# A change to a kernel

A Trainium2 kernel in Tile. Each change is traced through the code before it is run; then its result is given, and at the end why.

## The inputs

From the reference program:

~~~python
D_MODEL = 1024
BATCH = 1
SEQ = 512
DEPTH = 1
MIX_WIDTH = D_MODEL
NSA_WIDTH = MIX_WIDTH // 2
NSA_HEAD_DIM = 64
NSA_HEADS = NSA_WIDTH // NSA_HEAD_DIM
NSA_KV_HEADS = 2
NSA_GROUP = NSA_HEADS // NSA_KV_HEADS
NSA_KV_WIDTH = NSA_KV_HEADS * NSA_HEAD_DIM
CMP_STRIDE = 16
CMP_BLOCK = 2 * CMP_STRIDE
CMP_HIDDEN = 4 * NSA_HEAD_DIM
SEL_BLOCK = 64
N_SELECT = 16
WINDOW = 512
Q_BLOCK = 128
FORCED_SCORE = 1.0e4
MLSTM_WIDTH = MIX_WIDTH - NSA_WIDTH
MLSTM_HEADS = 4
MLSTM_V_DIM = MLSTM_WIDTH // MLSTM_HEADS
MLSTM_QK_DIM = MLSTM_V_DIM // 2
MLSTM_QK_WIDTH = MLSTM_HEADS * MLSTM_QK_DIM
MLSTM_CHUNK = 64
CONV_WIDTH = 4
REL_BUCKETS = 32
REL_MAX_DISTANCE = 128
MEM_TOKENS = 256
XATTN_HEADS = 4
XATTN_HEAD_DIM = D_MODEL // XATTN_HEADS
D_FF = -(-8 * D_MODEL // (3 * 256)) * 256
NORM_EPS = 1e-6
NEG_INF = -1.0e30
IN_WIDTH = sum(IN_SIZES)
IN_OFFSETS = tuple(int(o) for o in np.cumsum(IN_SIZES)[:-1])
DEPTH_2 = 2
N_A = DEPTH_2 // 2
N_B = DEPTH_2 - N_A
N_HEADS = 16
def setup_inputs(seed=0):
    out = dict(first_inputs(seed))
    for name, value in second_inputs(seed + 1).items():
        if name != "x":
            out[name + "_2"] = value
    return out
def setup_inputs(seed=0):
    import zlib
    import numpy as np
    out = dict(_drawn_inputs(seed))
    spreads = {}
    factors = {'cmp_pos_k': 8.0,
     'cmp_pos_v': 6.615,
     'conv_b': 5.522,
     'mlstm_norm': 3.57,
     'mix_norm_post': 3.404,
     'xattn_norm_pre': 4.263,
     'mem_norm': 2.747,
     'xattn_norm_post': 4.194,
     'ffn_norm_pre': 3.757,
     'ffn_norm_post': 5.925,
     'ffn1_norm_2': 8.0,
     'mix_norm_2': 8.0,
     'ffn2_norm_2': 8.0,
     'conv_b_pw1_2': 59.51,
     'conv_b_dw_2': 53.205,
     'conv_ln_g_2': 45.592,
     'conv_ln_b_2': 64.0,
     'conv_b_pw2_2': 61.584,
     'kv_norm_2': 26.468,
     'final_norm_2': 8.698}
    for name, (base, spread) in spreads.items():
        noise = np.random.default_rng([zlib.crc32(name.encode()), seed]).standard_normal(out[name].shape)
        drawn = base * np.exp(spread * noise) if base else spread * noise
        out[name] = __import__('jax').numpy.asarray(drawn.astype(out[name].dtype))
    for name, factor in factors.items():
        out[name] = (out[name] * factor).astype(out[name].dtype)
    return out
~~~

## The kernel

This version passes the check below. Parts that the changes do not touch are left out, as marked.

~~~python
import math
from contextlib import ExitStack
import numpy as np
import concourse.bass as bass
import concourse.tile as tile
from concourse import mybir
from concourse._compat import with_exitstack
F32 = mybir.dt.float32
F32R = mybir.dt.float32r
AF = mybir.ActivationFunctionType
ALU = mybir.AluOpType
P = 128
S = 512
D = 1024
KT = D // P
NT = S // P
DFF = 2816
FT = DFF // P
FH = FT // 2
MEM = 256
NEG = -1.0e30
FLOOR = 1.0e29
NSA_H = 8
BUCKETS = 32
CMP_N = 31
BW = 640
WB = (3, 4)
LAG = 3
XORDER = "Q0 Q1 Q2 P3 Q3 P4 S0 P5 S1 V0 Q4 Q5 P6 S2 V1 Q6 P7 Q7 S3 V2 V3"
WHOLE = slice(0, S)
HALVES = (slice(0, S // 2), slice(S // 2, S))
VECS = [
    ("mix_norm_pre", 8), ("mix_norm_post", 8), ("xattn_norm_pre", 8), ("mem_norm", 8),
    ("xattn_norm_post", 8), ("ffn_norm_pre", 8), ("ffn_norm_post", 8),
    ("ffn1_norm_0", 8), ("ffn1_norm_1", 8), ("mix_norm_0", 8), ("mix_norm_1", 8),
# ... lines 36 to 44 left out
VW = _o
@with_exitstack
def kernel_body(ctx: ExitStack, tc: tile.TileContext, t: dict, out: bass.AP, stop=None):
    nc = tc.nc
    const = ctx.enter_context(tc.tile_pool(name="const", bufs=1))
    act_p = ctx.enter_context(tc.tile_pool(name="act_p", bufs=1))
    wp = ctx.enter_context(tc.tile_pool(name="wp", bufs=3))
    dramp = ctx.enter_context(tc.tile_pool(name="dramp", bufs=1, space=bass.MemoryType.DRAM))
    uid = [0]
    def nm(s):
        uid[0] += 1
        return f"{s}_{uid[0]}"
    psum = ctx.enter_context(tc.tile_pool(name="psum", bufs=1, space=bass.MemoryType.PSUM))
    banks = {"mm": 2, "sc": 3, "tr": 2, "po": 1}
    turn = {"mm": ["mm", "tr", "mm", "tr", "po"], "at": ["sc"]}
    def ps_tile(tag):
        return psum.tile([P, 512], F32, tag=tag, bufs=banks[tag], name=nm(tag))
    def next_tile(kind):
        turn[kind].append(turn[kind].pop(0))
        return ps_tile(turn[kind][-1])
    def mm_tile():
        return next_tile("mm")
    def at_tile():
        return next_tile("at")
    def f32(ap):
        return ap.bitcast(F32)
    nhalf = const.tile([P, 4], F32, name="nhalf")
    nc.gpsimd.memset(nhalf, -0.5)
    nc.scalar.activation(const.tile([P, 4], F32, name="warm0"), nhalf, AF.Copy)
    vec = const.tile([P, VW], F32, name="vec")
    nc.scalar.dma_start(vec, t["vecs"])
    def load_x():
        xa = act_p.tile([P, KT, S], F32, name=nm("x"), tag="x")
        return xa, [xa[:, j] for j in range(KT)]
# ... lines 79 to 81 left out
    for j in range(KT):
        nc.sync.dma_start(x[j], t["xT"][j * P : (j + 1) * P, :])
        if j == KT - 2:
            w_next.append(wp.tile([P, D], F32, tag="wraw", bufs=WB[0], name="w_next"))
            nc.sync.dma_start(w_next[0], t["w_in_f"][1])
        if j == 0:
            w_first = wp.tile([P, D], F32, tag="wraw", bufs=WB[0], name="w_first")
# ... lines 89 to 91 left out
    ident = const.tile([P, P], F32, name="ident")
    nc.sync.dma_start(ident, t["ident"])
    tri = const.tile([P, P], F32, name="tri")
    nc.sync.dma_start(tri, t["tri"])
    t_strict = const.tile([P, P], F32, name="t_strict")
    nc.sync.dma_start(t_strict, t["tri_strict"])
    ones = const.tile([P, P], F32, name="ones")
    nc.vector.memset(ones, 1.0)
    def v(name, j):
        o = VOFF[name] + j
        return vec[:, o : o + 1]
# ... lines 103 to 116 left out
    def load_w(ap, width, raw=None, pieces=1, hp=1):
        if raw is None:
            raw = wp.tile([P, width], F32, tag="wraw", bufs=WB[0], name=nm("wraw"))
            nc.sync.dma_start(raw, ap)
        hi = wp.tile([P, width], F32R, tag="whi", bufs=WB[1], name=nm("whi"))
        lo = wp.tile([P, width], F32R, tag="wlo", bufs=WB[1], name=nm("wlo"))
        split(raw, hi, lo, pieces=pieces, hp=hp)
        return hi, lo
    def mm3(ps, lh, ll, rh, rl, start, stop):
        nc.tensor.matmul(ps, lh, rh, start=start, stop=False)
        nc.tensor.matmul(ps, lh, rl, start=False, stop=False)
        nc.tensor.matmul(ps, ll, rh, start=False, stop=stop)
    chain = []
    pe_order = ExitStack()
    def tick():
        if chain:
            chain[0][0] -= 1
            if chain[0][0] == 0:
                chain.pop(0)[1]()
    def order_pe():
        pe_order.enter_context(tc.manual_schedule(engines={mybir.EngineType.PE}))
    def free_pe():
        while chain:
            chain.pop(0)[1]()
        pe_order.close()
    def proj(ps, w, xs, ts=WHOLE):
        projs([(ps, w)], xs, ts)
    def projs(sets, xs, ts):
        for k in range(KT):
            sl = slice(k * P, (k + 1) * P)
            for ps, (hi, lo) in sets:
                mm3(ps[:, ts], hi[:, sl], lo[:, sl], xs[k][0][:, ts], xs[k][1][:, ts], k == 0, k == KT - 1)
                tick()
    def square_acc(src, j, state, ts=WHOLE, apart=False, eng=nc.gpsimd):
        if j == KT - 1 and apart:
            if "last" not in state:
                state["last"] = act_p.tile([P, S], F32, tag="sqlast", name=nm("sqlast"))
            nc.scalar.activation(state["last"][:, ts], src[:, ts], AF.Square)
            return
        sq = act_p.tile([P, S], F32, tag="sq", bufs=2, name=nm("sq"))
        nc.scalar.activation(sq[:, ts], src[:, ts], AF.Square)
        if j == 0:
            state["first"] = sq
        elif j == 1:
            state["acc"] = act_p.tile([P, S], F32, tag="sqacc", name=nm("sqacc"))
            eng.tensor_tensor(state["acc"][:, ts], state["first"][:, ts], sq[:, ts], ALU.add)
        else:
            eng.tensor_tensor(state["acc"][:, ts], state["acc"][:, ts], sq[:, ts], ALU.add)
    def inv_rms(state, eps=1e-6, ts=WHOLE, psum_only=False):
        if not state:
            for j in range(KT):
                square_acc(x[j], j, state, eng=nc.vector)
        sums = rms_sums(state, eps, ts)
        rt, pb = rms_rows(sums, ts)
        if psum_only:
            return rt, pb
        rb = act_p.tile([P, S], F32, tag="rb", bufs=2, name=nm("rb"))[:, : ts.stop - ts.start]
        nc.vector.tensor_copy(rb, pb)
        return rt, rb
    def rms_sums(state, eps, ts):
        n = (ts.stop - ts.start) // P
        pr = at_tile()
        accs = [state[k] for k in ("acc", "last") if k in state]
        for a, acc in enumerate(accs):
            for i in range(n):
                c = ts.start + i * P
                nc.tensor.matmul(pr[:, 4 * a + i : 4 * a + i + 1], acc[:, c : c + P], ones[:, 0:1], start=True, stop=True)
        ms = act_p.tile([P, 4], F32, tag="ms", bufs=2, name=nm("ms"))
        nc.vector.tensor_scalar(ms[:, :n], pr[:, :n], 1.0 / D, eps, ALU.mult, ALU.add)
        if len(accs) == 2:
            nc.vector.scalar_tensor_tensor(ms[:, :n], pr[:, 4 : 4 + n], 1.0 / D, ms[:, :n], ALU.mult, ALU.add)
        rt = act_p.tile([P, 4], F32, tag="rt", bufs=3, name=nm("rt"))
        nc.gpsimd.tensor_tensor(rt[:, :n], ms[:, :n], nhalf[:, :n], ALU.pow)
        return rt
    def rms_rows(rt, ts):
        n = (ts.stop - ts.start) // P
        pb = at_tile()
        for i in range(n):
            nc.tensor.transpose(pb[:, i * P : (i + 1) * P], rt[:, i : i + 1].to_broadcast([P, P]), ident)
        return rt, pb[:, : n * P]
    def split_x(j, gname):
        h = act_p.tile([P, S], F32R, tag=f"xh{j}", name=nm(f"xh{j}"))
        lo = act_p.tile([P, S], F32R, tag=f"xl{j}", name=nm(f"xl{j}"))
        split(x[j], h, lo, v(gname, j))
        return h, lo
    def post_norm_add(y, state, nxt):
        st2, xs = {}, []
        for j in range(KT):
            xs.append([act_p.tile([P, S], F32R, tag=f"x{q}{j}", name=nm(f"x{q}{j}")) for q in "hl"])
        def step(ts):
            sums = []
            def finish():
                _, rb = rms_rows(sums[0], ts)
                with tc.manual_schedule(engines={mybir.EngineType.DVE}):
                    for i in range(KT + LAG):
                        if i < KT:
                            nc.vector.tensor_tensor(y[i][:, ts], y[i][:, ts], rb, ALU.mult)
                            nc.gpsimd.tensor_tensor(x[i][:, ts], x[i][:, ts], y[i][:, ts], ALU.add)
                        if i >= LAG:
                            j = i - LAG
                            split(x[j][:, ts], xs[j][0][:, ts], xs[j][1][:, ts], v(nxt, j))
            chain.append([5, lambda: sums.append(rms_sums(state, 1e-6, ts))])
            chain.append([5, finish])
        return xs, st2, step
    def ffn(fp, xs, st, wg, wu, wd, out_cb, head=0, tail=0, step=None):
        r = []
        def up(p, pg, pu):
            if not r:
                r.append(inv_rms(st)[1])
            rb = r[0]
            gr = fp.tile([P, S], F32, tag="gr", bufs=2, name=nm("gr"))
            nc.vector.tensor_tensor(gr, pg, rb, ALU.mult)
            nc.scalar.activation(gr, gr, AF.Silu)
            su = fp.tile([P, S], F32, tag="su", bufs=2, name=nm("su"))
            nc.vector.tensor_tensor(su, pu, rb, ALU.mult)
            nc.vector.tensor_tensor(su, su, gr, ALU.mult)
            hh = fp.tile([P, S], F32R, tag=f"hh{p}", name=nm("hh"))
            hl = fp.tile([P, S], F32R, tag=f"hl{p}", name=nm("hl"))
            split(su, hh, hl)
            return hh, hl
        def down(half, n, ws, pd, h, ts=WHOLE):
            for k in range(FH):
                hi, lo = ws[k // 6]
                sl = slice(k % 6 * P, (k % 6 + 1) * P)
                mm3(pd[:, ts], hi[:, sl], lo[:, sl], h[k][0][:, ts], h[k][1][:, ts], k == 0, k == FH - 1)
                tick()
        for half in range(2):
            h = []
            nh = 0 if half else head
            ws = [[load_w(w[n], D, pieces=4) for w in (wg, wu)] for n in range(nh)]
            pss = [(mm_tile(), at_tile()) for n in range(nh)]
            for ts in HALVES:
                for n in range(nh):
                    projs(list(zip(pss[n], ws[n])), xs, ts)
            free_pe()
            for p in range(FH):
                n = half * FH + p
                if p < nh:
                    pg, pu = pss[p]
                else:
                    g = load_w(wg[n], D)
                    u = load_w(wu[n], D)
                    pg = mm_tile()
                    proj(pg, g, xs)
                    pu = at_tile()
                    proj(pu, u, xs)
                h.append(up(p, pg, pu))
            def load_down(n):
                return [load_w(wd[half, n][:, a * P : b * P], (b - a) * P) for a, b in ((0, 6), (6, FH))]
            nt = tail if half else 0
            for n in range(KT - nt):
                pd = mm_tile() if n % 2 else at_tile()
                down(half, n, load_down(n), pd, h)
                out_cb(half, n, pd, WHOLE)
            ws = {n: load_down(n) for n in range(KT - nt, KT)}
            pds = {n: mm_tile() if n % 2 else at_tile() for n in ws}
            if nt:
                order_pe()
            for ts in HALVES:
                for n in ws:
                    down(half, n, ws[n], pds[n], h, ts)
                    out_cb(half, n, pds[n], ts)
                if nt and step:
                    step(ts)
    def linear_out(xs, w, cb, tail=0, step=None):
        for n in range(KT - tail):
            wt = load_w(w[n], D)
            ps = mm_tile() if n % 2 else at_tile()
            proj(ps, wt, xs)
            cb(n, ps, WHOLE)
        ws = {n: load_w(w[n], D) for n in range(KT - tail, KT)}
        pss = {n: mm_tile() if n % 2 else at_tile() for n in ws}
        if tail:
            order_pe()
        for ts in HALVES:
            for n in ws:
                proj(pss[n], ws[n], xs, ts)
                cb(n, pss[n], ts)
            if step:
                step(ts)
    def dump():
        for j in range(KT):
            nc.sync.dma_start(out[j * P : (j + 1) * P, :], x[j])
    def open_pool(name, side, **kw):
        st_ = ExitStack()
        return st_, st_.enter_context(tc.tile_pool(name=name, bufs=1, side=side, **kw))
    raw0 = []
    xs, st = [], {}
    for j in range(KT):
        xs.append(split_x(j, "mix_norm_pre"))
        if j == 0:
            raw0.append(load_w(None, D, w_first, 2, 2))
    yn_s, yn = open_pool("yn", "left")
    ml_s, mp = open_pool("ml", "left")
    na_s, na = open_pool("na", "right")
    cmp_s, cq = open_pool("cq", "right")
    def feat(i):
        w = raw0.pop() if raw0 else load_w(t["w_in_f"][i], D, w_next.pop() if w_next else None, 2, 2)
        ps = mm_tile()
        proj(ps, w, xs)
        return ps
    cmpx = {}
    first = [feat(0), feat(1)]
    wide = load_w(t["w_in_f"][2], D)
    with tc.issue_after(last_hi[0].ins):
        for j in range(KT):
            square_acc(x[j], j, st, apart=True, eng=nc.vector)
    bq = cq
    relb = bq.tile([BUCKETS + 1, NSA_H], F32, name="relb")
    nc.vector.memset(relb[BUCKETS : BUCKETS + 1, :], NEG)
    nc.sync.dma_start(relb[0:BUCKETS, :], t["rel_bias_T"])
    onehot = bq.tile([P, 1024], F32, tag="Xh", name="onehot")[0 : BUCKETS + 1, 0:BW]
    nc.sync.dma_start(onehot, t["onehot"])
    flip = bq.tile([P, 2, 64], F32, tag="hidT", name="flip").rearrange("p a b -> p (a b)")
    nc.sync.dma_start(flip, t["flip"])
    urow = bq.tile([P, 1024], F32, tag="Xl", name="urow")[0:NSA_H, 0:BW]
    for c in range(2):
        pb = at_tile()
        sl = slice(c * 320, (c + 1) * 320)
        nc.tensor.matmul(pb[:NSA_H, :320], relb, onehot[:, sl], start=True, stop=True)
        nc.scalar.activation(urow[:, sl], pb[:NSA_H, :320], AF.Copy)
    uscr = dramp.tile([NSA_H, BW], F32, name="uscr")
    nc.scalar.dma_start(uscr, urow)
    got = []
    order_pe()
    chain.append([3, lambda: got.append(rms_sums(st, 1e-6, WHOLE))])
    chain.append([5, lambda: got.append(rms_rows(got[0], WHOLE)[1])])
    raw0.append(wide)
# ... lines 345 to 349 left out
    rb = act_p.tile([P, S], F32, tag="rb", bufs=2, name=nm("rb"))
    nc.vector.tensor_copy(rb, got[1])
    for ps, nme in zip(first, ("kc", "vc")):
        X = cq.tile([P, 2, 544], F32, name=f"X{nme}")
# ... lines 354 to 360 left out
    gsum = mp.tile([P, S], F32, name="gsum")
    nc.vector.tensor_tensor(gsum, ps, rb, ALU.mult)
    gsig = cq.tile([32, S], F32, name="gsig")
    nc.scalar.activation(gsig, gsum[0:32], AF.Sigmoid)
    _, T = load_x()
    def bias_tile(h):
        b = uscr[h : h + 1, 0:1]
        tf = mp.tile([P, 516], F32, tag=f"smo{h % 4}", name=nm("tf"))[:, :S]
        nc.scalar.dma_start(tf, bass.AP(tensor=b.tensor, offset=b.offset, ap=[[1, P], [1, S]]))
        pf = at_tile()
        nc.tensor.matmul(pf, flip, tf, start=True, stop=True)
        nc.scalar.activation(T[h], pf, AF.Copy, scale=-1.0)
    kz = {}
    for bi, br in enumerate(("slc", "win")):
        ps = feat(3 + bi) if bi else raw4
        for kv in range(2):
            z = na.tile([P, S], F32, name=f"kz_{br}{kv}")
# ... lines 378 to 382 left out
    kcz = na.tile([P, P], F32, name="kcz")
    nc.gpsimd.memset(kcz, 0.0)
    vbd = na.tile([P, P], F32, name="vbd")
    nc.gpsimd.memset(vbd, 0.0)
    w2 = cq.tile([P, 2, 2, P], F32, name="w2")
    nc.sync.dma_start(w2, t["cmp_w2"])
    def cmp_hidden(which, nme):
        X = cmpx[nme]
        Xp = cq.tile([P, 16, 2, 32], F32, tag="Xp", name=nm("Xp"))
        po = VOFF["pos_k" if which == 0 else "pos_v"]
# ... lines 393 to 397 left out
        Xh = cq.tile([P, 16, 64], F32R, tag="Xh", name=nm("Xh"))
        Xl = cq.tile([P, 16, 64], F32R, tag="Xl", name=nm("Xl"))
        split(Xp.rearrange("p a b c -> p a (b c)"), Xh, Xl)
        ph = at_tile()
        for c in range(4):
            hi, lo = load_w(t["cmp_w1"][which, c], 1024)
# ... lines 404 to 409 left out
    def cmp_out(which, ph):
        hid = cq.tile([64, 256], F32, tag="hid", name=nm("hid"))
        nc.scalar.activation(hid, ph[:64, :256], AF.Silu)
        pt = at_tile()
        for i in range(2):
            nc.tensor.transpose(pt[:, i * 64 : (i + 1) * 64], hid[:, i * P : (i + 1) * P], ident[0:64, 0:64])
        hidT = cq.tile([P, 2, 64], F32, tag="hidT", name=nm("hidT"))
        nc.vector.tensor_copy(hidT, pt[:, 0:128].rearrange("p (i c) -> p i c", i=2))
        pc = at_tile()
        if which == 0:
            for i in range(2):
# ... lines 421 to 431 left out
    for p in range(4):
        ps = feat(5 + p)
        q = na.tile([P, S], F32, name=f"qn{p}")
# ... lines 435 to 440 left out
    ig = act_p.tile([P, S], F32, tag="sq", bufs=2, name="ig")[0:4]
    fg = act_p.tile([P, S], F32, tag="sq", bufs=2, name="fg")[0:4]
# ... lines 443 to 445 left out
    ab = act_p.tile([P, S], F32, tag="sqacc", name="ab")[0:4]
# ... lines 447 to 450 left out
    Fc = act_p.tile([P, S], F32, tag="rb", bufs=2, name="Fc")[0:4]
    nc.vector.tensor_tensor_scan(Fc, ones[0:4, 0:1].to_broadcast([4, S]), fg, 0.0, ALU.mult, ALU.add)
    nc.vector.tensor_tensor(ig, ig, Fc, ALU.subtract)
    nM = act_p.tile([P, S], F32, tag="sqlast", name="nM")
# ... lines 455 to 457 left out
    nc.vector.tensor_tensor(fg, nM[0:4], Fc, ALU.subtract)
    pg = at_tile()
    for i in range(NT):
        nc.tensor.transpose(pg[:, i * 8 : i * 8 + 4], ig[:, i * P : (i + 1) * P], ident[0:4, 0:4])
        nc.tensor.transpose(pg[:, i * 8 + 4 : i * 8 + 8], fg[:, i * P : (i + 1) * P], ident[0:4, 0:4])
    Gt = mp.tile([P, NT, 4], F32, name="Gt")
    emt = mp.tile([P, NT, 4], F32, name="emt")
# ... lines 465 to 467 left out
    gtok = na.tile([P, NT, 24], F32, name="gtok")
    pg = at_tile()
    for i in range(NT):
        nc.tensor.transpose(pg[:, i * 32 : i * 32 + 24], gsig[0:24, i * P : (i + 1) * P], ident[0:24, 0:24])
    nc.vector.tensor_copy(gtok, pg[:, 0:128].rearrange("p (i c) -> p i c", i=4)[:, :, 0:24])
    def token_tiles(chunks, wd, xs_, ntok, cb, ws=None):
        per = 1024 // wd
        ws = ws or [load_w(c, 1024) for c in chunks]
        for i in range(ntok):
            ps = mm_tile()
            ts_ = slice(i * P, (i + 1) * P)
            for k in range(KT):
                hi, lo = ws[k // per]
                sl = slice((k % per) * wd, (k % per + 1) * wd)
                mm3(ps[:, :wd], xs_[k][0][:, ts_], xs_[k][1][:, ts_], hi[:, sl], lo[:, sl], k == 0, k == KT - 1)
                tick()
            cb(i, ps[:, :wd])
    vnsa = na.tile([P, NT, 256], F32, name="vnsa")
# ... lines 486 to 489 left out
    nw_s, nw = open_pool("nw", "right")
    ymix = []
    turn["mm"] = ["mm"]
    Pc = [nw.tile([P, P], F32, name=f"Pc{i}") for i in range(NT)]
    for i in range(NT):
        nc.gpsimd.memset(Pc[i], 0.0)
    def coef(sums, h, br, floor):
        sc = nw.tile([P, NT], F32, tag="coef", bufs=4, name=nm("coef"))
        if floor:
            nc.vector.tensor_scalar(sums, sums, 1e-30, None, ALU.max)
        nc.vector.reciprocal(sc, sums)
        nc.vector.tensor_tensor(sc, sc, gtok[:, :, 3 * h + br], ALU.mult)
        return sc
    def softmax_rows(ps, bias, ptile, sm, masked):
        nmx = nw.tile([P, 1], F32, tag="nmx", bufs=8, name=nm("nmx"))
        nc.vector.tensor_tensor_reduce(masked, ps, bias, 1.0, FLOOR, ALU.add, ALU.min, nmx)
        nc.scalar.activation(ptile, masked, AF.Exp, bias=nmx, scale=-1.0, accum_out=sm)
    def nsa_cmp(p):
        heads = (p, 4 + p)
        cs_ = [nw.tile([P, NT], F32, tag=f"cs{hx}", bufs=2, name=nm("cs")) for hx in range(2)]
        for i in range(NT):
            n_i = 8 * i + 7
            sc = ps_tile("sc")
            nc.tensor.matmul(sc[:, 0:P], qn[p][:, i * P : (i + 1) * P], kcz, start=True, stop=True)
            for hx, h in enumerate(heads):
                c0 = 415 - 128 * i
                msk = nw.tile([P, 32], F32, tag="cmsk", bufs=4, name=nm("cmsk"))
# ... lines 517 to 523 left out
    def nsa_cmp_out(p):
        po = ps_tile("po")
        ptc = ps_tile("tr")
        for i in range(NT):
            nc.tensor.transpose(ptc[:, i * P : (i + 1) * P], Pc[i], ident)
        PcT = nw.tile([P, S], F32, tag="PcT", name=nm("PcT"))
        nc.vector.tensor_copy(PcT, ptc)
        nc.tensor.matmul(po, vbd, PcT, start=True, stop=False)
        return po
    def nsa_scores(p, bi, hx):
        br, h = ("slc", "win")[bi], p + 4 * hx
        sums = nw.tile([P, NT], F32, tag="sums", bufs=4, name=nm("sums"))
        Ps = []
        for i in range(NT):
            L = (i + 1) * P
            sc = ps_tile("sc")
            nc.tensor.matmul(sc[:, :L], qn[p][:, i * P : (i + 1) * P], kz[br, hx][:, :L], start=True, stop=True)
            pt_ = nw.tile([P, L], F32, tag=f"P{i}", bufs=3, name=nm("P"))
# ... lines 542 to 547 left out
    def nsa_transpose(hx, Ps):
        pt = nw.tile([P, 1280], F32, tag=f"PT{hx}", name=nm("PT"))
        o = 0
        for js in ((0,), (1,), (2, 3)):
            tr = ps_tile("tr")
# ... lines 553 to 563 left out
    def nsa_values(po, bi, PT):
        o = 0
        for j in range(NT):
            n = S - j * P
            for hx in range(2):
                c0 = bi * 128 + hx * 64
                nc.tensor.matmul(po[64 * hx : 64 * hx + 64, j * P :], vnsa[:, j, c0 : c0 + 64],
                                 PT[hx][:, o : o + n], start=False, stop=bi == 1 and j == NT - 1)
            o += n
    units = [(p, bi, hx) for p in range(4) for bi in range(2) for hx in range(2)]
    live, PT, po = {}, {}, None
    nsa_cmp(0)
    for u in range(len(units) + 1):
        if u < len(units):
            live[u] = nsa_scores(*units[u])
        if u:
# ... lines 580 to 583 left out
            if hx == 1:
                nsa_values(po, bi, PT)
                if bi == 1:
                    yh = yn.tile([P, S], F32R, name=f"ynh{p}")
                    yl = yn.tile([P, S], F32R, name=f"ynl{p}")
                    split(po, yh, yl)
                    ymix.append((yh, yl))
            elif bi == 1 and p < 3:
                nsa_cmp(p + 1)
    qkm = []
    for c in range(4):
        ps = feat(9 + c)
        u = mp.tile([P, 516], F32, tag="smo3", name=nm("cu"))[:, : 3 + S]
        nc.gpsimd.memset(u[:, 0:3], 0.0)
        nc.vector.tensor_tensor(u[:, 3:], ps, rb, ALU.mult)
        a = mp.tile([P, 516], F32, tag=f"smo{c % 2}", name=nm("ca"))[:, :S]
# ... lines 600 to 603 left out
        if c < 2:
            zs = []
            for hf in range(2):
                z = mp.tile([P, S], F32, name=f"qm{c}{hf}")
# ... lines 608 to 612 left out
        else:
            z = mp.tile([P, S], F32, name=f"km{c}")
            nc.scalar.activation(z, a, AF.Silu, bias=v("conv_b", c))
            qkm.append(z)
    vml = mp.tile([P, NT, 4, 130], F32, name="vml")
    nc.gpsimd.memset(vml[:, :, :, 128:130], 1.0)
    for g in range(2):
        token_tiles([t["w_in_mv"][g, c] for c in range(2)], 256, xs, NT,
                    lambda i, ps, g=g: nc.scalar.activation(
                        vml[:, i, 2 * g : 2 * g + 2, 0:128], ps.rearrange("p (h d) -> p h d", h=2), AF.Copy,
                        scale=rt[:, i : i + 1]))
    smo = []
    for h in range(4):
        ps = feat(13 + h)
        z = mp.tile([P, 516], F32, tag=f"smo{h}", name=nm("smo"))[:, :S]
        nc.vector.tensor_tensor(z, ps, rb, ALU.mult)
        smo.append(z)
    nw_s.close()
    na_s.close()
    kv_s, kvm = open_pool("kvm", "right")
    kmem = [kvm.tile([P, MEM], F32, name=f"kmem{n}") for n in range(KT)]
    vmem = [kvm.tile([P, D], F32, name=f"vmem{i}") for i in range(2)]
    mm_s, mq = open_pool("mq", "right")
    mst, ms_ = {}, []
    for c in range(2):
        mraw = wp.tile([P, 4, MEM], F32, tag="wraw", bufs=WB[0], name=nm("memT"))
        nc.sync.dma_start(mraw, t["memT"][c].rearrange("p (k s) -> p k s", k=4))
        for k in range(4):
            j = 4 * c + k
            if j % 2 == 0:
                h2 = act_p.tile([P, 2, MEM], F32R, tag=f"xh{j // 2}", name=nm("memh"))
                l2 = act_p.tile([P, 2, MEM], F32R, tag=f"xl{j // 2}", name=nm("meml"))
            h, lo = h2[:, j % 2], l2[:, j % 2]
            split(mraw[:, k], h, lo, v("mem_norm", j))
            square_acc(mraw[:, k], j, mst, slice(0, MEM))
            ms_.append((h, lo))
    mrt, mrb = inv_rms(mst, ts=slice(0, MEM))
    lp_s, lp = open_pool("lp", "left")
    selh = lp.tile([P, 4, P], F32, name="selh")
    nc.gpsimd.memset(selh, 0.0)
    nc.scalar.dma_start(selh[0:4], t["selh"])
    for hp in range(2):
        As = {}
        for h in (2 * hp, 2 * hp + 1):
            pb = ps_tile("tr")
            nc.tensor.matmul(pb, selh[:, h], nM, start=True, stop=True)
            Mb = lp.tile([P, NT, P], F32, tag="Mb", name=nm("Mb"))
            pbv = pb.rearrange("p (i c) -> p i c", i=4)
            nc.vector.tensor_tensor(Mb, pbv, tri.unsqueeze(1).to_broadcast([P, NT, P]), ALU.add)
            for j in range(NT):
                n = S - j * P
                sc = ps_tile("sc")
                nc.tensor.matmul(sc[:, :n], qkm[2 + hp][:, j * P : (j + 1) * P], qkm[hp][h % 2][:, j * P :],
                                 start=True, stop=True)
                W = lp.tile([P, n], F32, tag=f"Wm{h % 2}{j}", name=nm("Wm"))
                nc.scalar.activation(W[:, 0:P], Mb[:, j], AF.Exp, bias=Gt[:, j, h : h + 1])
                if n > P:
                    nc.scalar.activation(W[:, P:], pb[:, (j + 1) * P :], AF.Exp, bias=Gt[:, j, h : h + 1])
                nc.vector.scalar_tensor_tensor(W, sc[:, :n], 0.125, W, ALU.mult, ALU.mult)
                As[h, j] = W
        yt = lp.tile([P, NT, 2, P], F32, tag="yt", name=nm("yt"))
        for i in range(NT):
            pn = ps_tile("sc").rearrange("p (h d) -> p h d", h=2)
            for hx in range(2):
                h = 2 * hp + hx
                for j in range(i + 1):
                    nc.tensor.matmul(pn[:, hx, 0:130], As[h, j][:, (i - j) * P : (i - j + 1) * P], vml[:, j, h],
                                     start=j == 0, stop=j == i)
            dn = lp.tile([P, 2], F32, tag="dn", bufs=4, name=nm("dn"))
            sq_ = lp.tile([P, 2], F32, tag="sqs", bufs=4, name=nm("sqs"))
            nsq = lp.tile([P, P], F32, tag="nsq", bufs=2, name=nm("nsq"))
            nc.scalar.activation(dn, pn[:, :, 128], AF.Abs)
            for hx in range(2):
                nc.scalar.activation(nsq, pn[:, hx, 0:P], AF.Square, accum_out=sq_[:, hx : hx + 1])
            nc.vector.tensor_tensor(dn, dn, emt[:, i, 2 * hp : 2 * hp + 2], ALU.max)
            nc.vector.scalar_tensor_tensor(dn, dn, 1e-6, dn, ALU.mult, ALU.mult)
            nc.vector.scalar_tensor_tensor(dn, sq_, 1.0 / 128, dn, ALU.mult, ALU.add)
            nc.gpsimd.tensor_tensor(dn, dn, nhalf[:, 0:2], ALU.pow)
            for hx in range(2):
                nc.vector.tensor_scalar(yt[:, i, hx], pn[:, hx, 0:P], dn[:, hx : hx + 1], None, ALU.mult)
        for hx in range(2):
            h = 2 * hp + hx
            nc.scalar.activation(smo[h], smo[h], AF.Sigmoid)
            tr = ps_tile("tr")
            for i in range(NT):
                nc.tensor.transpose(tr[:, i * P : (i + 1) * P], yt[:, i, hx], ident)
            nc.vector.tensor_tensor(smo[h], smo[h], tr, ALU.mult)
            yh = act_p.tile([P, S], F32R, tag=f"xh{4 + h}", name=nm("yh"))
            yl = act_p.tile([P, S], F32R, tag=f"xl{4 + h}", name=nm("yl"))
            split(smo[h], yh, yl, v("mlstm_norm", h))
            ymix.append((yh, yl))
    lp_s.close()
    ml_s.close()
    def mem_keys(n):
        w = load_w(t["w_xk"][n], D)
        ps = mm_tile()
        proj(ps, w, ms_, slice(0, MEM))
        nc.vector.tensor_tensor(kmem[n], ps[:, :MEM], mrb, ALU.mult)
    def mem_values(g, ws=None):
        token_tiles([t["w_xv"][g, c] for c in range(2)], 256, ms_, 2,
                    lambda i, ps: nc.scalar.activation(vmem[i][:, g * 256 : (g + 1) * 256], ps, AF.Copy,
                                                       scale=mrt[:, i : i + 1]), ws)
    for n in range(KT):
        mem_keys(n)
    for g in range(2):
        mem_values(g)
    xa, x = load_x()
    for j in range(KT):
        nc.sync.dma_start(x[j], t["xT"][j * P : (j + 1) * P, :])
    yp_s, yp = open_pool("yp", "left")
    y = [yp.tile([P, S], F32, name=f"y{j}") for j in range(KT)]
    yst = {}
    def y_cb(gname):
        def cb(n, ps, ts):
            square_acc(ps, n, yst, ts, True)
            nc.scalar.activation(y[n][:, ts], ps[:, ts], AF.Copy, scale=v(gname, n))
        return cb
    xs, st, norm = None, None, None
    def mix_step(ts):
        nonlocal xs, st, norm
        if norm is None:
            xs, st, norm = post_norm_add(y, yst, "xattn_norm_pre")
        norm(ts)
        mem_values(2 if ts == HALVES[0] else 3)
    linear_out(ymix, t["w_out"], y_cb("mix_norm_post"), 2, mix_step)
    yp_s.close()
    yn_s.close()
    mm_s.close()
    turn.update(mm=["mm", "tr"], at=["sc", "sc", "sc", "po"])
    if stop == "mix":
        dump()
        kv_s.close()
        return
    xp_s, xp = open_pool("xp", "left")
    qp_s, qp = open_pool("qp", "right")
    oh = []
    def x_proj(n):
        if n < head:
            ps = pss[n]
        else:
            wt = load_w(t["w_xq"][n], D)
            ps = mm_tile() if n % 2 else at_tile()
            proj(ps, wt, xs)
        return ps
    def x_query(n, ps):
        d = n % 2
        qf = qp.tile([P, S], F32, tag="qf", bufs=2, name=nm("qf"))
        nc.vector.scalar_tensor_tensor(qf, ps, 1.0 / 16.0, rb, ALU.mult, ALU.mult)
        h = qp.tile([P, S], F32R, tag=f"qxh{d}", bufs=2, name=nm("qxh"))
        lo = qp.tile([P, S], F32R, tag=f"qxl{d}", bufs=2, name=nm("qxl"))
        split(qf, h, lo)
        qx[n] = (h, lo)
    def x_scores(hd):
        km2, prs = [], []
        for d in range(2):
            h = qp.tile([P, MEM], F32R, tag=f"kh{d}", bufs=2, name=nm("kh"))
            lo = qp.tile([P, MEM], F32R, tag=f"kl{d}", bufs=2, name=nm("kl"))
            split(kmem[2 * hd + d], h, lo)
            km2.append((h, lo))
        for i in range(NT):
            sc = mm_tile()
            for d in range(2):
                q_, k_ = qx[2 * hd + d], km2[d]
                sl = slice(i * P, (i + 1) * P)
                mm3(sc[:, :MEM], q_[0][:, sl], q_[1][:, sl], k_[0], k_[1], d == 0, d == 1)
            st_ = qp.tile([P, 4], F32, tag="xst", bufs=8, name=nm("xst"))
            nc.vector.tensor_reduce(st_[:, 0:1], sc[:, :MEM], mybir.AxisListType.X, ALU.max, negate=True)
            pr = qp.tile([P, MEM], F32, tag="xpr", bufs=8, name=nm("xpr"))
            nc.scalar.activation(pr, sc[:, :MEM], AF.Exp, bias=st_[:, 0:1], accum_out=st_[:, 1:2])
            nc.vector.reciprocal(st_[:, 2:3], st_[:, 1:2])
            nc.gpsimd.tensor_scalar(pr, pr, st_[:, 2:3], 1.0, ALU.mult, ALU.mult)
            prs.append(pr)
        return prs
    def x_values(hd, prs):
        vs_ = []
        for m in range(2):
            h = qp.tile([P, 256], F32R, tag=f"vh{m}", name=nm("vh"))
            lo = qp.tile([P, 256], F32R, tag=f"vl{m}", name=nm("vl"))
            split(vmem[m][:, hd * 256 : hd * 256 + 256], h, lo)
            vs_.append((h, lo))
        pT = []
        for m in range(2):
            tr = at_tile()
            for i in range(NT):
                nc.tensor.transpose(tr[:, i * P : (i + 1) * P], prs[i][:, m * P : (m + 1) * P], ident)
            h = qp.tile([P, S], F32R, tag=f"pTh{m}", name=nm("pTh"))
            lo = qp.tile([P, S], F32R, tag=f"pTl{m}", name=nm("pTl"))
            split(tr, h, lo)
            pT.append((h, lo))
        for d in range(2):
            f = 2 * hd + d
            ps = mm_tile()
            for m in range(2):
                vh, vl = vs_[m]
                mm3(ps, vh[:, d * P : d * P + P], vl[:, d * P : d * P + P], pT[m][0], pT[m][1], m == 0, m == 1)
            h = xp.tile([P, S], F32R, name=f"oh{f}")
            lo = xp.tile([P, S], F32R, name=f"ol{f}")
            split(ps, h, lo)
            oh.append((h, lo))
    qx = {}
    head = 3
    ws = [load_w(t["w_xq"][n], D, pieces=4) for n in range(head)]
    pss = [mm_tile() if n % 2 else at_tile() for n in range(head)]
    for ts in HALVES:
        projs(list(zip(pss, ws)), xs, ts)
    free_pe()
    _, rb = inv_rms(st)
    prs = {}
    for step in XORDER.split():
        k, n = step[0], int(step[1:])
        if k == "P":
            pss[n:] = [x_proj(n)]
        elif k == "Q":
            x_query(n, pss[n])
        elif k == "S":
            prs[n] = x_scores(n)
        else:
            x_values(n, prs[n])
    qp_s.close()
    yp_s, yp = open_pool("yp2", "right")
    y = [yp.tile([P, S], F32, name=f"yx{j}") for j in range(KT)]
    yst = {}
    xs, st, step = post_norm_add(y, yst, "ffn_norm_pre")
    linear_out(oh, t["w_xo"], y_cb("xattn_norm_post"), 3, step)
    xp_s.close()
    yp_s.close()
    kv_s.close()
    if stop == "xattn":
        dump()
        return
    fs = ExitStack()
    fp = fs.enter_context(tc.tile_pool(name="fp", bufs=1))
    y = [fp.tile([P, S], F32, name=f"yf{j}") for j in range(KT)]
    yst = {}
    def ff_cb(half, n, ps, ts):
        if half == 0:
            nc.scalar.activation(y[n], ps, AF.Copy)
        else:
            nc.vector.tensor_tensor(y[n][:, ts], y[n][:, ts], ps[:, ts], ALU.add)
            square_acc(y[n], n, yst, ts, True)
            nc.scalar.activation(y[n][:, ts], y[n][:, ts], AF.Copy, scale=v("ffn_norm_post", n))
    xs2, st2, step = post_norm_add(y, yst, "ffn1_norm_0")
    ffn(fp, xs, st, t["wg0"], t["wu0"], t["wd0"], ff_cb, 2, 2, step)
    xs, st = xs2, st2
    fs.close()
    if stop == "ffn":
        dump()
        return
    last_add = [None]
    def half_ffn(xs, st, idx, nxt, head=0, tail=0, step=None, ap=False):
        st2, xs2 = {}, []
        def cb(half, n, ps, ts):
            last_add[0] = nc.vector.scalar_tensor_tensor(x[n][:, ts], ps[:, ts], 0.5, x[n][:, ts], ALU.mult, ALU.add)
            if half == 1:
                if nxt is not None:
                    xs2.append(split_x(n, nxt))
                square_acc(x[n], n, st2, ts, ap)
        with tc.tile_pool(name=f"fp{idx}", bufs=1) as fp:
            ffn(fp, xs, st, t[f"wg{idx}"], t[f"wu{idx}"], t[f"wd{idx}"], cb, head, tail,
                step and (lambda ts: step(st2, ts)))
        return xs2, st2
    xs, st = half_ffn(xs, st, 1, "mix_norm_0", head=2)
    if stop == "f1":
        dump()
        return
    rt, rb = inv_rms(st)
    cs = ExitStack()
    cp = cs.enter_context(tc.tile_pool(name="cp", bufs=1))
    conv = []
    macc = cp.tile([P, S], F32, name="macc")
    lst = {}
    dmask = cp.tile([P, 32], F32, name="dmask")
    nc.scalar.dma_start(dmask, t["dmask"])
    wtap = cp.tile([P, KT * 32], F32, name="wtap")
    nc.scalar.dma_start(wtap, t["w_tap"])
    G = 5
    def gate(j, pg, pa, gl, ts):
        gt = cp.tile([P, S], F32, tag="gt", bufs=2, name=nm("gt"))[:, ts]
        nc.vector.tensor_tensor(gt, pg[:, ts], rb[:, ts], ALU.mult)
        nc.scalar.activation(gt, gt, AF.Sigmoid, bias=v("b_pw1", KT + j))
        g = gl[:, 30 + ts.start : 30 + ts.stop]
        nc.vector.tensor_tensor(g, pa[:, ts], rb[:, ts], ALU.mult)
        nc.vector.scalar_tensor_tensor(g, g, v("b_pw1", j), gt, ALU.add, ALU.mult)
    def replicate(gl, R, ts):
        c0 = ts.start + 4 * G - 4 if ts.start else 0
        w = ts.stop + 4 * G - 4 - c0
        scr = dramp.tile([P, S + 4 * G], F32, tag="glscr", bufs=2, name=nm("glscr"))
        nc.sync.dma_start(scr[:, : w + 4], gl[:, c0 : c0 + w + 4])
        for r in range(4):
            a = scr[0:1, r : r + 1]
            nc.sync.dma_start(R[32 * r : 32 * r + 32, :, c0 : c0 + w],
                              bass.AP(tensor=a.tensor, offset=a.offset, ap=[[S + 4 * G, 32], [32 * (S + 4 * G), 4], [1, w]]))
    def glu_tiles(j):
        sets = [(at_tile(), load_w(t["w_pw1"][KT + j], D)), (mm_tile(), load_w(t["w_pw1"][j], D))]
        gl = cp.tile([P, 544], F32, tag="gl", bufs=3, name=nm("gl"))
        nc.gpsimd.memset(gl[:, 0:30], 0.0)
        R = cp.tile([P, 4, S + 4 * G - 4], F32, tag="R", bufs=2, name=nm("R"))
        wbd = cp.tile([P, 4 * G, 32], F32, tag="wbd", bufs=2, name=nm("wbd"))
        nc.gpsimd.tensor_tensor(wbd, dmask.unsqueeze(1).to_broadcast([P, 4 * G, 32]),
                                wtap[:, 32 * j : 32 * j + 4 * G].unsqueeze(2).to_broadcast([P, 4 * G, 32]), ALU.mult)
        conv.append(cp.tile([P, S], F32, name=f"conv{j}"))
        return sets, gl, R, wbd
    def glu(j, sets, gl, R, wbd, ts=WHOLE):
        if ts == WHOLE:
            for ps, w in sets:
                proj(ps, w, xs)
        else:
            projs(sets, xs, ts)
        gate(j, sets[0][0], sets[1][0], gl, ts)
        replicate(gl, R, ts)
    def depthwise(j, sets, gl, R, wbd, ts=WHOLE):
        pc = at_tile()
        for g in range(G):
            for cg in range(4):
# ... lines 927 to 930 left out
        c2 = cp.tile([P, S], F32, tag="c2", bufs=2, name=nm("c2"))[:, ts]
# ... lines 932 to 945 left out
    def ln_sums(ts):
        n = (ts.stop - ts.start) // P
        pr = at_tile()
        for last in range(2):
            for q, accs in enumerate(((macc, conv[-1]), (lst["acc"], lst["last"]))):
# ... lines 951 to 954 left out
        lm = cp.tile([P, 8], F32, tag="lm", bufs=2, name=nm("lm"))[:, : 2 * n]
        nc.vector.tensor_scalar(lm, pr[:, 0 : 2 * n], 1.0 / D, None, ALU.mult)
        nc.vector.scalar_tensor_tensor(lm, pr[:, 2 * n : 4 * n], 1.0 / D, lm, ALU.mult, ALU.add)
        m2 = cp.tile([P, 4], F32, tag="m2", bufs=2, name=nm("m2"))[:, :n]
# ... lines 959 to 961 left out
    def ln_mean(n, lm, m2, ts):
        pmu = at_tile()
        for i in range(n):
            nc.tensor.transpose(pmu[:, i * P : (i + 1) * P], lm[:, i : i + 1].to_broadcast([P, P]), ident)
        mu = cp.tile([P, S], F32, tag="mu", name=nm("mu"))[:, : n * P]
# ... lines 967 to 975 left out
    def ln_finish(n, lm, m2, ts):
        pb = at_tile()
        for i in range(n):
            nc.tensor.transpose(pb[:, i * P : (i + 1) * P], m2[:, i : i + 1].to_broadcast([P, P]), ident)
        for j in range(KT):
            c = conv[j][:, ts]
            last = nc.vector.tensor_tensor(c, c, pb[:, : n * P], ALU.mult)
            nc.scalar.activation(c, c, AF.Silu, bias=v("ln_b", j), scale=v("ln_g", j))
            split(c, ys[j][0][:, ts], ys[j][1][:, ts])
        return last
# ... lines 986 to 994 left out
    tl = glu_tiles(j)
    glu(j, *tl, ts=HALVES[0])
    depthwise(j - 1, *pend)
    ws = [load_w(t["w_pw2"][n], D, pieces=2) for n in range(2)]
    glu(j, *tl, ts=HALVES[1])
    nc.scalar.activation(cp.tile([P, 1], F32, name="warm"), ident[:, 0:1], AF.Silu)
    depthwise(j, *tl, ts=HALVES[0])
    ys = [[act_p.tile([P, S], F32R, tag=f"x{q}{j}", name=nm(f"c{q}{j}")) for q in "hl"] for j in range(KT)]
    sums = ln_sums(HALVES[0])
    ln_mean(*sums, HALVES[0])
    last = ln_finish(*sums, HALVES[0])
    depthwise(j, *tl, ts=HALVES[1])
    st2, xs2 = {}, []
    def pw2_cb(n, ps, ts):
        nc.vector.scalar_tensor_tensor(x[n], ps, v("b_pw2", n), x[n], ALU.add, ALU.add)
        xs2.append(split_x(n, "ffn2_norm_0"))
        square_acc(x[n], n, st2)
    with tc.issue_after(last.ins):
        ws += [load_w(t["w_pw2"][n], D, pieces=4) for n in (2, 3)]
    pss = [mm_tile() if n % 2 else at_tile() for n in range(4)]
    sums = []
    chain.append([8, lambda: sums.extend(ln_sums(HALVES[1]))])
    chain.append([5, lambda: ln_mean(*sums, HALVES[1])])
    chain.append([6, lambda: ln_finish(*sums, HALVES[1])])
    sets = list(zip(pss, ws))
    for ts in HALVES:
        projs(sets[:2], ys, ts)
        projs(sets[2:], ys, ts)
    free_pe()
    for n in range(KT):
        if n < 4:
            ps = pss[n]
        else:
            wt = load_w(t["w_pw2"][n], D)
            ps = mm_tile() if n % 2 else at_tile()
            proj(ps, wt, ys)
        pw2_cb(n, ps, WHOLE)
# ... lines 1032 to 1040 left out
    kp = kvs.enter_context(tc.tile_pool(name="kp", bufs=1))
    rt, rb = inv_rms(st)
    ksh = []
    for n in range(KT):
        w = load_w(t["w_k"][n], D)
        ps = mm_tile()
        proj(ps, w, xs)
        k_ = kp.tile([P, S], F32, tag=f"ksh{n}", name=f"ksh{n}")
        nc.vector.tensor_tensor(k_, ps, rb, ALU.mult)
        ksh.append(k_)
    vsh = kp.tile([P, NT, D], F32, name="vsh")
# ... lines 1052 to 1063 left out
    sp = ss.enter_context(tc.tile_pool(name="sp", bufs=1))
    at_out = []
    def stick_proj(ps, w, half):
        hi, lo = w
        for k in range(4 * half, 4 * half + 4):
            sl = slice(k * P, (k + 1) * P)
            mm3(ps, hi[:, sl], lo[:, sl], xs[k][0], xs[k][1], k == 0, k == KT - 1)
    def stick_scores(n, hx, ps):
        qz = sp.tile([P, S], F32, tag=f"qz{hx}", bufs=2, name=nm("qz"))
# ... lines 1073 to 1076 left out
        for i in range(NT):
            L = (i + 1) * P
            sc = mm_tile()
            nc.tensor.matmul(sc[:, :L], qz[:, i * P : (i + 1) * P], ksh[n][:, :L], start=True, stop=True)
            be = sp.tile([P, L], F32, tag=f"be{i}", bufs=2, name=nm("be"))
            ob = sp.tile([P, S + 1], F32, tag="ob", bufs=3, name=nm("ob"))
            rm = sp.tile([P, S], F32, tag="rm", bufs=3, name=nm("rm"))
            dg = sp.tile([P, P], F32, tag="dg", bufs=3, name=nm("dg"))
# ... lines 1085 to 1097 left out
    def stick_transpose(hx, Ws):
        pt = sp.tile([P, 1280], F32, tag=f"PT{hx}", bufs=1, name=nm("PT"))
        o = 0
        for js in ((0,), (1,), (2, 3)):
            tr = at_tile()
            c = 0
            for j in js:
# ... lines 1105 to 1113 left out
    def stick_values(n, PTs):
        po = at_tile()
        o = 0
        for j in range(NT):
# ... lines 1118 to 1123 left out
        h = kp.tile([P, S], F32R, tag=f"ksh{n}", name=f"sh{n}")
        lo = sp.tile([P, S], F32R, name=f"sl{n}")
        split(po, h, lo)
        at_out.append((h, lo))
    w = load_w(t["w_q"][0], D)
    qps = mm_tile()
    for half in range(2):
        stick_proj(qps, w, half)
    Wl, PTs = None, []
    for u in range(2 * KT + 1):
# ... lines 1134 to 1137 left out
        if n + 1 < KT:
            if hx == 0:
                w = load_w(t["w_q"][n + 1], D)
                qps = mm_tile()
            stick_proj(qps, w, hx)
        if u:
# ... lines 1144 to 1149 left out
    def wo_cb(n, ps, ts):
        nc.vector.tensor_tensor(x[n], x[n], ps, ALU.add)
        xs2.append(split_x(n, "ffn2_norm_1"))
        square_acc(x[n], n, st2)
    linear_out(at_out, t["w_o"], wo_cb)
    ss.close()
    kvs.close()
# ... lines 1157 to 1160 left out
    def final(st, ts):
        if ts == HALVES[0]:
            sums = []
            chain.append([5, lambda: sums.append(rms_sums(st, 1e-6, ts))])
            chain.append([5, lambda: rows.append(rms_rows(sums[0], ts)[1])])
            return
        rows.append(inv_rms(st, ts=ts, psum_only=True)[1])
        with tc.issue_after(last_add[0].ins):
            for ts, rb in zip(HALVES, rows):
                rs = act_p.tile([P, S], F32, tag="rb", bufs=2, name=nm("rs"))
# ... lines 1171 to 1182 left out
def _tile_cols(w):
    K, N = w.shape
    return np.ascontiguousarray(w.reshape(K // P, P, N // P, P).transpose(2, 1, 0, 3)).reshape(N // P, P, K)
def _tile_rows(w, per):
    K, N = w.shape
    return np.ascontiguousarray(w.reshape(K // (P * per), per, P, N).transpose(0, 2, 1, 3)).reshape(-1, P, per * N)
def _quarters(w):
    return np.stack([_tile_rows(w[:, g : g + 256], 4) for g in range(0, w.shape[1], 256)])
def _tile_down(w):
    a = w.reshape(2, FH, P, KT, P).transpose(0, 3, 2, 1, 4)
    return np.ascontiguousarray(a).reshape(2, KT, P, FH * P)
def _bucket(d):
    n = np.maximum(d, 0)
    nf = np.maximum(n, 1).astype(np.float32)
    big = 16 + (np.log(nf / np.float32(16)) / np.float32(math.log(8.0)) * np.float32(16)).astype(np.int32)
    return np.where(n < 16, n, np.minimum(big, BUCKETS - 1))
def _layout(i):
# ... lines 1200 to 1231 left out
    d["w_in_mv"] = _quarters(mv)
    wo = i["w_out"][0]
    d["w_out"] = _tile_cols(np.concatenate([wo[:512][pair], wo[512:]], axis=0))
    d["cmp_w1"] = np.stack([_tile_rows(i["cmp_w1_k"][0], 4), _tile_rows(i["cmp_w1_v"][0], 4)])
    w2 = np.stack([np.concatenate([i[n][0], i[n][0]], axis=1) for n in ("cmp_w2_k", "cmp_w2_v")])
# ... lines 1237 to 1255 left out
    def col(a):
        return a.reshape(-1, P).T
    gbias = np.zeros((P, 2), f)
    gbias[32:36, 0], gbias[64:68, 1] = i["mlstm_gate_bias"][0][0], i["mlstm_gate_bias"][0][1]
    vs = {
        "mix_norm_pre": col(i["mix_norm_pre"][0]), "mix_norm_post": col(i["mix_norm_post"][0]),
        "xattn_norm_pre": col(i["xattn_norm_pre"][0]), "mem_norm": col(i["mem_norm"][0]),
        "xattn_norm_post": col(i["xattn_norm_post"][0]), "ffn_norm_pre": col(i["ffn_norm_pre"][0]),
# ... lines 1264 to 1278 left out
def kernel(**inputs):
    import concourse.bacc as _bacc
    from concourse.bass_utils import run_bass_kernel_spmd as _run
    arrays = _layout({k: np.asarray(a) for k, a in inputs.items()})
    nc = _bacc.Bacc("TRN2", target_bir_lowering=False, num_devices=1)
    t = {k: nc.dram_tensor(k, a.shape, mybir.dt.from_np(a.dtype), kind="ExternalInput").ap() for k, a in arrays.items()}
    out = nc.dram_tensor("outT", (D, S), F32, kind="ExternalOutput").ap()
    with tile.TileContext(nc, schedule_with_timeline_sim=True) as tc:
        kernel_body(tc, t, out)
    r = _run(nc, [arrays], core_ids=[0])
    return np.ascontiguousarray(np.asarray(r.results[0]["outT"]).T)[None]
~~~

## The check

Each version is built for the chip and then run in the instruction-level simulator with its race detector on. The run must end, and the outputs must be finite and agree with the reference within bounds. A version can fail by a data race, a semaphore race, a deadlock, NaN or inf, wrong values, a read of memory that it has not written, or a refusal by the build. The simulator fills memory that was never written with NaN and refuses most reads of bytes that still belong to an earlier tile. Tile gives a tile its slot at its first write; tiles of one tag take their slots in the order in which the code first writes them, while other ready work may be reordered; a deadlock over slots is found when the kernel is built.

## Change 1, to the kernel above

~~~diff
--- before.py
+++ after.py
@@ -714,7 +714,7 @@
                                                        scale=mrt[:, i : i + 1]), ws)
     for n in range(KT):
         mem_keys(n)
-    for g in range(2):
+    for g in range(4):
         mem_values(g)
     xa, x = load_x()
     for j in range(KT):
@@ -733,8 +733,7 @@
         if norm is None:
             xs, st, norm = post_norm_add(y, yst, "xattn_norm_pre")
         norm(ts)
-        mem_values(2 if ts == HALVES[0] else 3)
-    linear_out(ymix, t["w_out"], y_cb("mix_norm_post"), 2, mix_step)
+    linear_out(ymix, t["w_out"], y_cb("mix_norm_post"), 3, mix_step)
     yp_s.close()
     yn_s.close()
     mm_s.close()
~~~

### Trace

1. The diff, hunk by hunk.
 - `for g in range(4):` puts all four `mem_values` groups before `load_x`. It touches `vmem[0..1]` columns 0..1023, tag "mm" PSUM, `wp` slots, `ms_` and `mrt`.
 - `mix_step` loses `mem_values(2 ...)`. It now only calls `norm(ts)`, so 16 `tick()` calls per half are gone.
 - The tail goes from 2 to 3: n=5,6,7 run in halves. Tags are "mm", "sc", "whi"/"wlo" and "sq".

2. Early `mem_values`: are its inputs written and its columns complete? `ms_` (tags xh0..3) and `mrt` come from the memory-norm block above. Each g writes `vmem[i][:, g * 256 : (g + 1) * 256]`, so g=0..3 covers 1024 columns before `x_values` reads them. Each PSUM tile is emptied by an ACT copy, which frees its "mm" bank. Closed by `vmem[i]` being [P, D].

3. Tail of 3: do the banks suffice? Here `turn["mm"]` is ["mm"] and "at" is ["sc"]. n=5 and n=7 hold both "mm" banks and n=6 holds one of three "sc". With `mem_values` gone, nothing else asks for "mm" until n=5 and n=7 are done. `rms_sums` and `rms_rows` take the other two "sc". Three weight pairs fit `WB[1]` = 4.

4. First half's chain: `norm(HALVES[0])` appends [5, sums] and [5, finish]. The second half gives 3*8 = 24 ticks: sums at n=5's fifth tick, finish at n=6's second. By then `yst` has "acc" and "last" for the first half. The splits into xh4..7 wait for `ymix` reads, which end with n=7 and need nothing from those splits. This half holds together.

5. Second half's chain: who ticks it? `norm(HALVES[1])` appends two entries and no `tick()` follows in `linear_out`. They stay pending past `yp_s.close()` and the `turn.update(...)`, and fire in the w_xq `projs`, 24 ticks per half. Sums come at tick 5 and finish at tick 10, both inside the first half, so xs second-half columns are written in the code before their reads.

6. Is `y` overwritten after `yp_s.close()`? Tiles of `xp` are first written in `x_values`, whose data come through `qx` from projections over all of xs, hence after every `y` read in `finish`. The qp tiles are likewise first written after `free_pe()`. No clobber follows from the printed lines.

7. The moved calls also draw from the rotation. After the update, "at" is [sc, sc, sc, po], so every fourth `at_tile()` is "po", with one bank. Before the change, sums and rows of the second half were drawn earlier, during `mem_values(3)`. Now two more draws fall after it. Numbering them:
 - pss n=0,2: 1, 2 (sc); chain sums 3 (sc), rows 4 (po).
 - `inv_rms(st)`: 5, 6 (sc). pss 0 and 2 hold two "sc"; sums is freed by the `ms` read, then rows uses that bank. No block here.
 - P4: 7; V0: 8 (po), 9; P6: 10; V1: 11, 12 (po); V2: 13, 14; V3: 15, 16 (po). V's tiles are emptied by `split`.
 - `linear_out(oh, ..., 3, step)`: n=0,2,4 are 17, 18, 19; n=6 is 20 (po); first-half sums 21, rows 22.

8. Into `ffn(..., 2, 2, step)` with head=2: `pss = [(mm_tile(), at_tile()) for n in range(nh)]` draws 23 (sc) and 24 (po). So `pss[1][1]` is the single "po" bank, written by the head `projs`. The pending chain draws 25 and 26 (both sc). Then `up(0, ...)` runs `r.append(inv_rms(st)[1])`: sums is 27 (sc) and `pb` in `rms_rows` is 28 (po).

9. Can 28 get its slot? Tile 24 is released only after `nc.vector.tensor_tensor(su, pu, rb, ALU.mult)` in `up(1)`. That reads `rb`, copied by `nc.vector.tensor_copy(rb, pb)` from tile 28, whose transposes wait for the bank of tile 24. The wait is circular.

10. Does the count fit the passing code? There the x section makes 14 draws; n=0,2,4,6 are 15, 16 (po), 17, 18; sums and rows 19, 20 (po); head pu tiles 21, 22 (sc); chain 23, 24 (po); `inv_rms` 25, 26 (sc). No cycle there, and the shift by two creates it. All `at_tile` calls in this stretch are printed, if `split`'s hidden body draws none.

11. Weighing: the memory values, first-half chain, xs ordering and late `y` accesses all hold. The slot cycle on "po" between `pss[1][1]` and `pb` exists on every schedule, since tag order follows the code. The forecast is a deadlock over slots, expected at build time.

Verdict before the run: it deadlocks (chance of passing: 4 in 100).

### Result

The version deadlocked.

~~~text
DeadlockException: Deadlock detected!
Tile po_1132_5649 (needed by I-5650, InstMatmult from kernel.py::195) is waiting for a slot of tag 'po' of pool 'psum' (bufs=1); all of that tag's slots are held by po_1115_5374.
Tile mm_1172_5832 (needed by I-5833, InstMatmult from kernel.py::126) is waiting for a slot of tag 'mm' of pool 'psum' (bufs=2); all of that tag's slots are held by mm_1112_5371, mm_1148_5688.
Tile sc_1173_5857 (needed by I-5858, InstMatmult from kernel.py::126) is waiting for a slot of tag 'sc' of pool 'psum' (bufs=3); all of that tag's slots are held by sc_1113_5372, sc_1149_5713, sc_1161_5785.
Tile tr_1184_5904 (needed by I-5905, InstMatmult from kernel.py::126) is waiting for a slot of tag 'tr' of pool 'psum' (bufs=2); all of that tag's slots are held by tr_1114_5373, tr_1160_5760.
Tile whi_1191_5966 (needed by I-5968, InstActivation from kernel.py::109) is waiting for a slot of tag 'whi' of pool 'wp' (bufs=4); all of that tag's slots are held by whi_1167_5822, whi_1170_5828, whi_1179_5894, whi_1182_5900.
Tile wraw_1205_6042 (needed by I-6043, InstDMACopy from kernel.py::120) is waiting for a slot of tag 'wraw' of pool 'wp' (bufs=3); all of that tag's slots are held by wraw_1190_5964, wraw_1193_5970, wraw_1202_6036.
If the tiles on a line above must be live at the same time, raise bufs= for their tag or give some of them another tag.
  line 1285, in kernel: with tile.TileContext(nc, schedule_with_timeline_sim=True) as tc:
~~~

## Trying a fix

Steps 7 to 9 found it. `po_1132_5649`, needed by I-5650 at line 195, is `pb` of `inv_rms` in `up(0)`; its holder `po_1115_5374` is `pssu`'s counterpart `pssu`-free tile `pss[1][1]`. The other lines are backlog. The repair tried here absorbs the two extra "at" draws.

~~~diff
--- before.py
+++ after.py
@@ -816,4 +816,5 @@
         projs(list(zip(pss, ws)), xs, ts)
     free_pe()
+    turn["at"] = ["sc", "po", "sc", "sc"]
     _, rb = inv_rms(st)
     prs = {}
~~~

With the rotation set after `free_pe()`, `inv_rms(st)` draws sc then po, as in the passing kernel, and every later "at" draw keeps its old tag, so both head `pu` tiles get "sc". The rows tile waits only for the pending `finish` to leave "po". The remaining risk is the late reads of `y` after `yp_s.close()`, which the simulator has not yet judged; the later cross-attention tail already uses that pattern, so the risk is small. Chance of passing: 88 in 100.

The patched version passed the check.

The pass confirms that restarting the list after `free_pe()` cures the fault for the check; it was not run on a chip. Both parts of the change stay. The late `y` reads passed too. The cause's "`pssu`'s counterpart `pssu`-free tile" names nothing in the kernel: the holder is simply `pss[1][1]`. The protection is still a count: in `ffn`, `pss = [(mm_tile(), at_tile()) for n in range(nh)]` would meet "po" again, with the same cycle, after another shift of two or three draws, and is the other place to mend.

## Why change 1 failed

The rule comes from the code and the message: a tile held until a later read must not occupy the one bank of a tag from which that read's own input is still to be drawn. The kernel before the change was protected only by its count, with the head pair's `pu` tiles at draws 21 and 22, both "sc", and the `rms_rows` of `up(0)` at draw 26.

On a chip. The build stops while the instructions are being ordered, so no program exists and nothing reaches a chip.

The trace in hindsight. The forecast was right. Step 9 decided it, and it holds: `su` in `up(1)` releases draw 24, yet needs the `rb` that comes from draw 28. Recounted, step 7's 16 draws up to V3, step 8's 23 to 28 and step 10's 14 and 26 all agree with `XORDER` and the printed calls. The message agrees too: one mm, one sc, one tr, one po in consecutive names is the head pair order, and the later sc holders `sc_1149` and `sc_1161` fit draws 29 and 30. Steps 7 and 10 rest on `split`, whose body is left out, drawing no `at_tile()`; the result bears this out. Step 5's deferral is part of that count, since without it the head tiles would be draws 21 and 22. The message does not test steps 2 to 4 and 6, but the patched version keeps their lines and passed.

To carry over. When an edit adds, removes or moves draws of a rotating PSUM tag list, for example by deferring work past a reset of the list, recount every draw that follows. Check that no tile held until a later read shares a one-bank tag with a tile that this read needs and that is first written after the held one.
